# A change to a kernel

A Trainium2 kernel in Tile. Each change is traced through the code before it is run; then its result is given, and at the end why.

## The inputs

From the reference program:

~~~python
D_MODEL = 1024
BATCH = 1
SEQ = 256
DEPTH = 2
HEAD_DIM = 64
A_HEADS = 4
IDX_HEADS = 8
IDX_DIM = 64
DSA_TOPK_MAX = 256
DSA_IDX_SCALE = (IDX_HEADS ** -0.5) * (IDX_DIM ** -0.5)
B_HEADS = 4
MOBA_BLOCK = 256
MOBA_TOPK = 3
MOBA_Q_CHUNK = 64
C_HEADS = 8
Q_BLOCK = 128
D_FF = 2816
ROPE_THETA = 10000.0
RMS_EPS = 1e-6
A_WIDTH = A_HEADS * HEAD_DIM
B_WIDTH = B_HEADS * HEAD_DIM
C_WIDTH = C_HEADS * HEAD_DIM
MIX_WIDTH = A_WIDTH + B_WIDTH + C_WIDTH
IN_SIZES = (A_WIDTH, HEAD_DIM, HEAD_DIM, IDX_HEADS * IDX_DIM, IDX_DIM, IDX_HEADS,
            B_WIDTH, B_WIDTH, B_WIDTH,
            C_WIDTH, C_WIDTH, C_WIDTH, C_HEADS, C_WIDTH)
IN_WIDTH = sum(IN_SIZES)
kernel_name = "hybrid_dsa_moba_fox_macaron"
_drawn_inputs = setup_inputs
def setup_inputs(seed: int = 0) -> dict:
    key = jax.random.key(seed)
    ks = jax.random.split(key, 24)
    def w(k, shape, fan_in):
        return jax.random.normal(k, shape, jnp.float32) * (fan_in ** -0.5)
    def gain(k, shape):
        return 1.0 + 0.05 * jax.random.normal(k, shape, jnp.float32)
    return {
        "x": jax.random.normal(ks[0], (BATCH, SEQ, D_MODEL), jnp.float32),
        "ffn1_norm": gain(ks[1], (DEPTH, D_MODEL)),
        "ffn1_w_gate": w(ks[2], (DEPTH, D_MODEL, D_FF), D_MODEL),
        "ffn1_w_up": w(ks[3], (DEPTH, D_MODEL, D_FF), D_MODEL),
        "ffn1_w_down": w(ks[4], (DEPTH, D_FF, D_MODEL), D_FF),
        "mix_norm": gain(ks[5], (DEPTH, D_MODEL)),
        "w_in": w(ks[6], (DEPTH, D_MODEL, IN_WIDTH), D_MODEL),
        "forget_bias": jax.random.uniform(ks[7], (DEPTH, C_HEADS), jnp.float32, 1.0, 4.0),
        "a_q_norm": gain(ks[8], (DEPTH, HEAD_DIM)),
        "a_k_norm": gain(ks[9], (DEPTH, HEAD_DIM)),
        "b_q_norm": gain(ks[10], (DEPTH, HEAD_DIM)),
        "b_k_norm": gain(ks[11], (DEPTH, HEAD_DIM)),
        "c_q_norm": gain(ks[12], (DEPTH, HEAD_DIM)),
        "c_k_norm": gain(ks[13], (DEPTH, HEAD_DIM)),
        "w_out": w(ks[14], (DEPTH, MIX_WIDTH, D_MODEL), MIX_WIDTH),
        "ffn2_norm": gain(ks[15], (DEPTH, D_MODEL)),
        "ffn2_w_gate": w(ks[16], (DEPTH, D_MODEL, D_FF), D_MODEL),
        "ffn2_w_up": w(ks[17], (DEPTH, D_MODEL, D_FF), D_MODEL),
        "ffn2_w_down": w(ks[18], (DEPTH, D_FF, D_MODEL), D_FF),
    }
def setup_inputs(seed=0):
    import zlib
    import numpy as np
    out = dict(_drawn_inputs(seed))
    spreads = {}
    factors = {'a_q_norm': 6.051,
     'a_k_norm': 5.381,
     'b_q_norm': 6.539,
     'b_k_norm': 7.018,
     'c_q_norm': 6.051,
     'c_k_norm': 5.632}
    for name, (base, spread) in spreads.items():
        noise = np.random.default_rng([zlib.crc32(name.encode()), seed]).standard_normal(out[name].shape)
        drawn = base * np.exp(spread * noise) if base else spread * noise
        out[name] = __import__('jax').numpy.asarray(drawn.astype(out[name].dtype))
    for name, factor in factors.items():
        out[name] = (out[name] * factor).astype(out[name].dtype)
    return out
~~~

## The kernel

This version passes the check below. Parts that the changes do not touch are left out, as marked.

~~~python
import itertools
from contextlib import ExitStack
import numpy as np
import concourse.bass as bass
import concourse.tile as tile
from concourse import mybir
from concourse._compat import with_exitstack
F32 = mybir.dt.float32
F32R = mybir.dt.float32r
I32 = mybir.dt.int32
AF = mybir.ActivationFunctionType
ALU = mybir.AluOpType
AX = mybir.AxisListType
PSUM = bass.MemoryType.PSUM
P = 128
S = 256
D = 1024
KT = D // P
DFF = 2816
NF = DFF // P
DEPTH = 2
HD = 64
TOPK = 64
EPS = 1e-6
NEG = -1e30
IDX_SCALE = (8 ** -0.5) * (64 ** -0.5)
RSQRT_MAGIC = 1597463007.0 - (1 << 22) - (1 << 30)
RAW_BUFS = 5
SPLIT_BUFS = 8
HID_BUFS = 6
DOWN_LAG = 4
OUT_TAIL = 3
AC_ORDER = """
# ... lines 34 to 37 left out
HALVES_AHEAD = 2
WARM = 6
BRIDGE = 3
B_TURN, A_ROPE, B_STEP, A_ROOT, A_TURN, SUMS_STEP, MASK_STEP = 18.5, 19.1, 20, 24, 26.8, 25.3, 28.4
CHUNKS = [
# ... lines 43 to 51 left out
OUT_ORDER = [2, 3, 0, 1, 4, 5, 6, 7]
class Weights:
    def __init__(self, tc, raw_pool, split_pool):
        self.nc = tc.nc
        self.raw_pool, self.split_pool = raw_pool, split_pool
        self.raws, self.units = [], []
        self.raw_tiles, self.split_tiles, self.srcs = {}, {}, {}
        self.left = []
        self.by_hand = 0
        self.n_dma = self.n_raw_done = self.n_split = self.n_low = self.n_used = 0
    def add_raw(self, shape, parts):
        self.raws.append((shape, parts))
        self.left.append(0)
        return len(self.raws) - 1
    def add_unit(self, raw, view, n, shape):
        self.units.append((raw, view, n, shape))
        self.left[raw] += 1
    def issue(self):
        while self.n_dma < len(self.raws) and self.n_dma < self.n_raw_done + RAW_BUFS:
            shape, parts = self.raws[self.n_dma]
            n = shape[0] * shape[1]
            t = self.raw_pool.tile([P, 2048], F32, name="raw", tag="raw")
            self.raw_tiles[self.n_dma] = t[:, :n].rearrange("p (a b) -> p a b", a=shape[0])
            if self.n_dma >= self.by_hand:
                for i in range(len(parts)):
                    self.load(self.n_dma, i)
            self.n_dma += 1
    def load(self, raw, i):
        at, src = self.raws[raw][1][i]
        self.nc.sync.dma_start(self.raw_tiles[raw][at], src)
    def pump(self, count=1, low=None):
        for _ in range(count):
            if self.n_split - self.n_used >= SPLIT_BUFS - 1:
                return
            if self.n_split < len(self.units):
                self.high()
            if self.n_low < self.n_split - (self.n_split < len(self.units)):
                self.low(low)
    def high_tiles(self):
        raw, view, n, shape = self.units[self.n_split]
        src = view(self.raw_tiles[raw])
        h = self.split_pool.tile([P, 1024], F32R, name="wh", tag="wh")
        l = self.split_pool.tile([P, 1024], F32R, name="wl", tag="wl")
        hv = h[:, :n].rearrange("p (a b) -> p a b", a=shape)
        lv = l[:, :n].rearrange("p (a b) -> p a b", a=shape)
        self.split_tiles[self.n_split] = (hv, lv)
        self.srcs[self.n_split] = src
        self.n_split += 1
        return src, hv, lv
    def high(self):
        src, hv, _ = self.high_tiles()
        self.nc.scalar.copy(hv, src)
    def low(self, engine=None):
        hv, lv = self.split_tiles[self.n_low]
        (engine or self.nc.vector).tensor_tensor(lv, self.srcs[self.n_low], hv.bitcast(F32), op=ALU.subtract)
        self.low_done()
    def low_done(self):
        del self.srcs[self.n_low]
        raw = self.units[self.n_low][0]
        self.n_low += 1
        self.left[raw] -= 1
        if self.left[raw] == 0:
            self.n_raw_done += 1
            self.issue()
    def take(self):
        while self.n_low <= self.n_used:
            self.low()
        r = self.split_tiles.pop(self.n_used)
        self.n_used += 1
        return r
@with_exitstack
def kernel_body(ctx: ExitStack, tc: tile.TileContext, x, ffn1_norm, ffn1_w_gate, ffn1_w_up, ffn1_w_down,
# ... lines 124 to 126 left out
    cp = ctx.enter_context(tc.tile_pool(name="cp", bufs=1))
    raw_pool = ctx.enter_context(tc.tile_pool(name="raw", bufs=RAW_BUFS))
    split_pool = ctx.enter_context(tc.tile_pool(name="split", bufs=SPLIT_BUFS))
    xp = ctx.enter_context(tc.tile_pool(name="xp", bufs=1))
    hp = ctx.enter_context(tc.tile_pool(name="hp", bufs=HID_BUFS))
    tp = ctx.enter_context(tc.tile_pool(name="tp", bufs=9))
    sm = ctx.enter_context(tc.tile_pool(name="sm", bufs=4))
    at = ctx.enter_context(tc.tile_pool(name="at", bufs=1))
    pp = ctx.enter_context(tc.tile_pool(name="pp", bufs=4))
    dram = ctx.enter_context(tc.tile_pool(name="dram", bufs=1, space=bass.MemoryType.DRAM))
    psum = ctx.enter_context(tc.tile_pool(name="psum", bufs=4, space=PSUM))
    ctx.enter_context(tc.manual_schedule())
    V, A, G, T = nc.vector, nc.scalar, nc.gpsimd, nc.tensor
    def bank(tag):
        return psum.tile([P, 512], F32, name="ps_" + tag, tag=tag)
    def tmp(n):
        return tp.tile([P, 512], F32, name="tmp", tag="tmp")[:, :n]
    trunk = xp.tile([P, 2, D], F32, name="trunk")
    cst = cp.tile([P, 512], F32, name="cst")
    ident = cp.tile([P, P], F32, name="ident")
    rows, more_rows = tmp(P)[:16], tmp(P)[:32]
    gT = cp.tile([P, 48], F32, name="gT")
    def load_gains(to, g, eng):
        eng.dma_start(to, g.rearrange("l (k p) -> (l k) p", p=P))
    def turn_gains():
        ps = bank("gu")
        T.transpose(ps[:, :16], rows, ident[:16, :16])
        V.tensor_copy(gT[:, 0:16], ps[:, :16])
    ones = cp.tile([P, P], F32, name="ones")
    G.memset(ones, 1.0)
    minus_half = cp.tile([P, 32], F32, name="minus_half")
    G.memset(minus_half, -0.5)
    G.affine_select(out=ident, in_=ones, pattern=[[-1, P]], compare_op=ALU.is_equal, fill=0.0, base=0,
                    channel_multiplier=1)
    def load_x(mp):
        cols = slice(256 * mp, 256 * mp + 256)
        nc.sync.dma_start(trunk[:, :, cols], x[0].rearrange("(t p) d -> p t d", p=P)[:, :, cols])
    load_x(0)
    load_gains(rows, ffn1_norm, nc.scalar)
    A.activation(tmp(P), ones, AF.Exp)
    def head_gains(l):
        gb = cp.tile([P, 6, HD], F32, name="gb", tag="gb")
        for i, g in enumerate((a_q_norm, a_k_norm, b_q_norm, b_k_norm, c_q_norm, c_k_norm)):
            nc.sync.dma_start(gb[:, i], bass.AP(tensor=g.tensor, offset=g.offset + l * HD, ap=[[0, P], [1, HD]]))
        return gb
    W = Weights(tc, raw_pool, split_pool)
    def add_ffn(wg, wu, wd, first=False):
        gsrc, usrc, dsrc = (w.rearrange("(k p) c -> p k c", p=P) for w in (wg, wu, wd))
        rid = {}
        def half(kind, i):
            j = i // 2
            if (kind, j) not in rid:
                if kind == "d":
                    rid[kind, j] = W.add_raw((2, D), [(np.s_[:], dsrc[:, 2 * j:2 * j + 2, :])])
                else:
                    src = gsrc if kind == "g" else usrc
                    src = src[:, :, 256 * j:256 * j + 256]
                    cuts = [np.s_[:]]
                    if first and j < 2:
                        cuts = ([np.s_[:, 0:2], np.s_[:, 2:4], np.s_[:, 4:8]],
                                [np.s_[:, :, 0:P], np.s_[:, :, P:2 * P]])[j]
                    rid[kind, j] = W.add_raw((KT, 256), [(c, src[c]) for c in cuts])
            o = i % 2
            if kind == "d":
                W.add_unit(rid[kind, j], lambda r, o=o: r[:, o:o + 1, :], D, 1)
            elif first and j == 0:
                W.add_unit(rid[kind, j], lambda r, o=o: r[:, 4 * o:4 * o + 4], D, 4)
            else:
                W.add_unit(rid[kind, j], lambda r, o=o: r[:, :, o * P:(o + 1) * P], D, KT)
        for f in range(NF):
            half("g", f)
            half("u", f)
            if f == NF - 1:
                half("d", f - 1 - DOWN_LAG)
            if DOWN_LAG <= f != NF - 2:
                half("d", f - DOWN_LAG)
        for k in range(NF - DOWN_LAG, NF):
            half("d", k)
    def add_mixer(wi, wo):
        isrc = wi.rearrange("(k p) c -> p k c", p=P)
        osrc = wo.rearrange("(k p) c -> p k c", p=P)
        for _, cols in CHUNKS:
            n = sum(c[1] for c in cols)
            for hf in range(2):
                r = W.add_raw((4, n), [(np.s_[:, :, o:o + w], isrc[:, 4 * hf:4 * hf + 4, c:c + w])
                                       for c, w, o in cols])
                for i in range(2):
                    W.add_unit(r, lambda r, i=i: r[:, 2 * i:2 * i + 2, :], 2 * n, 2)
        for j in range(0, 8, 2):
            k0 = OUT_ORDER[j]
            r = W.add_raw((2, D), [(np.s_[:], osrc[:, k0:k0 + 2, :])])
            for i in range(2):
                W.add_unit(r, lambda r, i=i: r[:, i:i + 1, :], D, 1)
    for l in range(DEPTH):
        add_ffn(ffn1_w_gate[l], ffn1_w_up[l], ffn1_w_down[l], l == 0)
        add_mixer(w_in[l], w_out[l])
        add_ffn(ffn2_w_gate[l], ffn2_w_up[l], ffn2_w_down[l])
    W.by_hand = 4
    W.n_raw_done -= RAW_BUFS - 4
    W.issue()
    for m in range(2):
        if m:
            load_x(m)
        for i in range(2):
            W.load(i, m)
    for mp in range(2, 4):
        load_x(mp)
    for i in range(2):
        W.load(i, 2)
    load_gains(more_rows[0:16], mix_norm, nc.sync)
    load_gains(more_rows[16:32], ffn2_norm, nc.sync)
    for m in range(2):
        for i in range(2):
            W.load(2 + i, m)
    W.n_raw_done += RAW_BUFS - 4
    W.issue()
    fb = cp.tile([P, DEPTH, 8], F32, name="fb")
    def load_small():
        nc.sync.dma_start(cst, const)
        nc.sync.dma_start(fb, bass.AP(tensor=forget_bias.tensor, offset=forget_bias.offset,
                                      ap=[[0, P], [8, DEPTH], [1, 8]]))
    tri = cst[:, 0:128]
    future = cst[:, 128:256]
    cs = cst[:, 256:512].rearrange("p (t c) -> p t c", t=2)
    causal = cp.tile([P, 3 * P], F32, name="causal")
    cq = [at.tile([P, 8, HD], F32, name=f"cq{t}", tag=f"cq{t}") for t in range(2)]
    ck = [at.tile([P, 8, HD], F32, name=f"ck{t}", tag=f"ck{t}") for t in range(2)]
    va = [at.tile([P, 8, 65], F32, name=f"va{t}", tag=f"va{t}") for t in range(2)]
    vA = [at.tile([P, HD], F32, name=f"vA{t}", tag=f"vA{t}") for t in range(2)]
    vB = [at.tile([P, 4, HD], F32, name=f"vB{t}", tag=f"vB{t}") for t in range(2)]
    for t in range(2):
        G.memset(va[t][:, :, 64:65], 1.0)
    def mm(o, l, r, start, stop):
        T.matmul(o, l, r, start=start, stop=stop, skip_group_check=True)
    def mm3(o, lhs, rhs, start, stop):
        mm(o, lhs[0], rhs[0], start, False)
        mm(o, lhs[0], rhs[1], False, False)
        mm(o, lhs[1], rhs[0], False, stop)
    def rsqrt(dst, src, per, n, tag):
        y = sm.tile([P, 32], F32, name="y_" + tag, tag="y_" + tag, bufs=1)[:, :n]
        V.tensor_scalar(dst, src, per, EPS, op0=ALU.mult, op1=ALU.add)
        G.tensor_tensor(y, dst, minus_half[:, :n], op=ALU.pow)
        return y
    class Norm:
        def __init__(self, which, l):
            self.col = 16 * which + 8 * l
            self.x = xp.tile([P, KT, 2, S], F32R, name="xhl", tag="xhl")
            self.h, self.l = self.x[:, :, 0], self.x[:, :, 1]
            self.ss = sm.tile([P, 4], F32, name="ss4", tag="ss4")
        def high(self, m, src):
            A.activation(self.h[:, m], src, AF.Copy, scale=gT[:, self.col + m:self.col + m + 1])
        def low(self, m, src):
            V.scalar_tensor_tensor(self.l[:, m], src, gT[:, self.col + m:self.col + m + 1],
                                   self.h[:, m].bitcast(F32), op0=ALU.mult, op1=ALU.subtract)
        def turn(self, mp):
            ps = bank("acc").rearrange("p (m s) -> p m s", m=2)
            for t in range(2):
                for i in range(2):
                    T.transpose(ps[:, i, t * P:(t + 1) * P], trunk[:, t, (2 * mp + i) * P:(2 * mp + i + 1) * P], ident)
            return ps
        def half(self, c):
            ps = [self.turn(2 * c + i) for i in range(2)]
            srcs = [(4 * c + i, ps[i // 2][:, i % 2]) for i in range(4)]
            for m, src in srcs:
                self.high(m, src)
            for m, src in srcs:
                self.low(m, src)
            for t in range(2):
                self.squares(t, c)
        def squares(self, t, c):
            A.activation(tmp(512), trunk[:, t, 512 * c:512 * c + 512], AF.Square,
                         accum_out=self.ss[:, 2 * c + t:2 * c + t + 1])
        def sums(self):
            a = sm.tile([P, 2], F32, name="msq", tag="msq")
            V.tensor_tensor(a, self.ss[:, 0:2], self.ss[:, 2:4], op=ALU.add)
            self.r = rsqrt(a, a, 1.0 / D, 2, "n")
        def broadcast(self, more=False):
            ps = bank("acc")
            for t in range(2):
                T.transpose(ps[:, t * P:(t + 1) * P], self.r[:, t:t + 1].to_broadcast([P, P]), ident)
            if more:
                T.transpose(ps[:, S:S + 32], more_rows, ident[:32, :32])
            self.rb = xp.tile([P, S], F32, name="rb", tag="rb")
            A.copy(self.rb, ps[:, :S])
            if more:
                A.copy(gT[:, 16:48], ps[:, S:S + 32])
    def tokens(o, q, hid, w, start, stop, cols=slice(0, 512)):
        t, c = q % 2, q // 2
        mm3(o, [h[:, t * P:(t + 1) * P] for h in hid], [v[:, 0, 512 * c + cols.start:512 * c + cols.stop] for v in w],
            start, stop)
    def residual(q, ps, factor, cols=slice(0, 512)):
        t, c = q % 2, q // 2
        d = trunk[:, t, 512 * c + cols.start:512 * c + cols.stop]
        V.scalar_tensor_tensor(d, ps, factor, d, op0=ALU.mult, op1=ALU.add)
        return d
    def ffn(norm, nxt, aside=None, first=False):
        hid = {}
        def down(k):
            w = W.take()
            for q in range(4):
                tokens(acc[q], q, hid[k], w, k == 0, False)
            del hid[k]
        def finish(ks):
            ws = [(k, W.take()) for k in ks]
            dst = out[0].rearrange("(t p) d -> p t d", p=P)
            for q in range(4):
                for c in ((0, 512),) if q < 3 else ((0, 256), (256, 512)):
                    c = slice(*c)
                    o = bank("gu")[:, :S] if c.start else acc[q][:, c]
                    if c.start:
                        residual(q, acc[q][:, c], 0.25, c)
                    for k, w in ws:
                        tokens(o, q, hid[k], w, c.start > 0 and k == ks[0], k == ks[-1], c)
                    d = residual(q, o, 0.25, c)
                    at = 512 * (q // 2) + c.start
                    nc.sync.dma_start(dst[:, q % 2, at:at + c.stop - c.start], d)
        class Pair:
            def __init__(self, ws=None):
                self.ws = ws or [[[v[:, k] for k in range(KT)] for v in W.take()] for _ in range(2)]
                self.ps = [bank("gu").rearrange("p (a b) -> p a b", a=2) for _ in range(2)]
            def wide(self, ks):
                for w, ps in zip(self.ws, self.ps):
                    for k in ks:
                        mm(ps, w[0][k], norm.x[:, k], k == 0, False)
            def narrow(self, ks):
                for w, ps in zip(self.ws, self.ps):
                    for k in ks:
                        mm(ps[:, 0], w[1][k], norm.h[:, k], False, k == KT - 1)
            def swapped(self, between):
                for w, ps in zip(self.ws, self.ps):
                    for k in range(KT):
                        mm(ps[:, 0], w[1][k], norm.h[:, k], k == 0, False)
                between()
                for w, ps in zip(self.ws, self.ps):
                    for k in range(KT):
                        mm(ps, w[0][k], norm.x[:, k], False, k == KT - 1)
                return self.ps
            def both(self, ks=range(KT)):
                self.wide(ks)
                self.narrow(ks)
                return self.ps
        def summed(ps):
            o = tmp(S)
            A.copy(o, ps[:, 1])
            V.tensor_tensor(o, ps[:, 0], o, op=ALU.add)
            return o
        def gated(t_):
            V.tensor_tensor(t_, t_, norm.rb, op=ALU.mult)
            th = tmp(S)
            A.activation(th, t_, AF.Tanh, scale=0.5)
            return t_, th
        def hidden(f, t_, th, u, pumps=1):
            late = f >= NF - 2
            V.tensor_tensor(t_, u, t_, op=ALU.mult)
            hh = hp.tile([P, S], F32R, name="hh", tag="hh")
            hl = hp.tile([P, S], F32R, name="hl", tag="hl")
            (V.tensor_copy if late else A.copy)(hh, t_)
            if not late:
                W.pump(pumps)
            V.tensor_tensor(hl, t_, hh.bitcast(F32), op=ALU.subtract)
            if late:
                W.pump(pumps)
            hid[f] = (hh, hl)
        def silu(t_, th):
            V.scalar_tensor_tensor(t_, th, 1.0, t_, op0=ALU.add, op1=ALU.mult)
            V.tensor_tensor(t_, t_, norm.rb, op=ALU.mult)
        def opening():
            low = [W.high_tiles() for _ in range(2)]
            p0, p1 = (Pair([[[v[:, k, f * P:(f + 1) * P] for k in range(4)] for v in (h, l)] for _, h, l in low])
                      for f in range(2))
            def split(i, m, high, E):
                src, h, l = low[i]
                ks = slice(2 * m, 2 * m + 2)
                high(h[:, ks], src[:, ks])
                E.tensor_tensor(l[:, ks], src[:, ks], h[:, ks].bitcast(F32), op=ALU.subtract)
            def wide(i, k):
                for p in (p0, p1):
                    mm(p.ps[i], p.ws[i][0][k], norm.x[:, k], k == 0, False)
            def narrow(i, k):
                for p in (p0, p1):
                    mm(p.ps[i][:, 0], p.ws[i][1][k], norm.h[:, k], False, False)
            def turn(mp):
                ps = []
                for m in (2 * mp, 2 * mp + 1):
                    ps.append(bank("acc")[:, :S])
                    for t in range(2):
                        T.transpose(ps[-1][:, t * P:(t + 1) * P], trunk[:, t, m * P:(m + 1) * P], ident)
                return ps
            def parts(mp, ps):
                for i in range(2):
                    norm.high(2 * mp + i, ps[i])
                for i in range(2):
                    norm.low(2 * mp + i, ps[i])
            def squares(c):
                for t in range(2):
                    norm.squares(t, c)
            xT = turn(0)
            warm_up(BRIDGE)
            for m in range(2):
                ks = (2 * m, 2 * m + 1)
                parts(m, xT)
                split(0, m, G.tensor_copy, V)
                split(1, m, A.copy, G)
                for k in ks:
                    wide(0, k)
                if m:
                    xT = turn(2)
                for k in ks:
                    narrow(0, k)
                if m:
                    squares(0)
                    parts(2, xT)
                xT = turn(2 * m + 1)
                for k in ks:
                    wide(1, k)
                for k in ks:
                    narrow(1, k)
            parts(3, xT)
            for _ in range(2):
                W.low_done()
                W.take()
            src, h, _ = W.high_tiles()
            G.tensor_copy(h, src)
            W.high()
            W.low()
            W.low()
            squares(1)
            high = [W.take() for _ in range(2)]
            for f, p in enumerate((p0, p1)):
                for w, u in zip(p.ws, high):
                    for part, v in zip(w, u):
                        part.extend(v[:, k, f * P:(f + 1) * P] for k in range(4))
            return p0, p1
        lo, hi = range(KT // 2), range(KT // 2, KT)
        if first:
            p0, p1 = opening()
        else:
            p0, p1 = Pair(), Pair()
            p0.wide(lo)
            norm.half(1)
            p0.narrow(lo)
            p1.both(lo)
        W.pump()
        norm.sums()
        (g0, u0), (g1, u1) = p0.both(hi), p1.ps
        W.pump()
        g0, u0 = summed(g0), summed(u0)
        W.pump()
        p1.wide(hi)
        norm.broadcast(first)
        p1.narrow(hi)
        W.pump()
        t_, th = gated(g0)
        if not first:
            W.pump()
        silu(t_, th)
        hidden(0, t_, th, u0, int(not first))
        acc = [bank("acc") for _ in range(4)]
        for f in range(1, NF):
            last = f == NF - 1
            def lagging():
                if DOWN_LAG <= f != NF - 2:
                    down(f - DOWN_LAG - last)
            if f == 1:
                g, u = g1, u1
            elif f % 2:
                g, u = Pair().swapped(lagging)
            else:
                p = Pair()
                p.wide(range(KT))
                lagging()
                p.narrow(range(KT))
                g, u = p.ps
            if last:
                W.pump()
            low_first = first and f == 1
            g = summed(g)
            if low_first:
                W.low()
            if not last:
                u = summed(u)
            t_, th = gated(g)
            if last:
                W.low()
                down(f - DOWN_LAG)
            else:
                if low_first:
                    W.high()
                else:
                    W.pump()
                if f == 1:
                    lagging()
                if f >= DOWN_LAG:
                    W.pump()
            silu(t_, th)
            hidden(f, t_, th, summed(u) if last else u, 3 if last else 1 + (first and f in (2, 3)))
            if f == 4 and first:
                load_small()
            if f == 8 and aside:
                aside()
        ks = list(range(NF - DOWN_LAG, NF))
        return tail(acc, hid, ks, 0.25, nxt) if nxt else finish(ks)
    def tail(acc, rhs, ks, factor, make_norm, late=None):
        nxt = make_norm()
        ws = dict(zip(ks, [W.take() for _ in ks]))
        def part(q, some):
            for k in some:
                tokens(acc[q], q, rhs[k], ws[k], False, k == ks[-1])
        ahead = [0] * 4
        if late:
            part(0, ks[:2])
            part(1, ks[:1])
            late()
            part(1, ks[1:2])
            part(2, ks[:1])
            ahead = [2, 2, 1, 0]
        for q in range(4):
            part(q, ks[ahead[q]:])
            residual(q, acc[q], factor)
            if q == 2:
                nxt.half(0)
        W.pump()
        return nxt
    tab = at.tile([P, 4, 2, 2, HD], F32, name="tab")
    gc = at.tile([P, HD], F32, name="gc")
    gq = at.tile([P, HD], F32, name="gq")
    def mixer_tables(l):
        gb = head_gains(l)
        for i in range(4):
            g = gb[:, i]
            if i % 2 == 0:
                G.tensor_tensor(gq, g, eighth, op=ALU.mult)
                g = gq
            gs = g[:, None, :].to_broadcast([P, 2, HD])
            G.tensor_tensor(tab[:, i, 0], cs[:, :, 0:64], gs, op=ALU.mult)
            G.tensor_tensor(tab[:, i, 1, :, 0:32], cs[:, :, 64:96], gs[:, :, 32:64], op=ALU.mult)
            G.tensor_tensor(tab[:, i, 1, :, 32:64], cs[:, :, 96:128], gs[:, :, 0:32], op=ALU.mult)
        G.tensor_tensor(gc, gb[:, 4], gb[:, 5], op=ALU.mult)
        G.tensor_tensor(gc, gc, eighth, op=ALU.mult)
    eighth = cp.tile([P, HD], F32, name="eighth")
    G.memset(eighth, HD ** -0.5)
    def mixer(l, norm, nxt):
        side, count = [], itertools.count()
        step = [0]
        def at_step(n, fn):
            side.append((n, next(count), fn))
        def run_side():
            due = sorted(x for x in side if x[0] <= step[0])
            for x in due:
                x[2]()
            side[:] = [x for x in side if x[0] > step[0]]
        def heads(ap, n):
            return ap.rearrange("p (h d) -> p h d", h=n)
        def rope(x, ta, tb, E=G):
            n = x.shape[1]
            bc = lambda a: a[:, None, :].to_broadcast([P, n, a.shape[1]])
            b = tp.tile([P, S], F32, name="swapped", tag="swapped", bufs=2)
            b = heads(b[:, :n * HD], n)
            G.tensor_tensor(b[:, :, 0:32], x[:, :, 32:64], bc(tb[:, 0:32]), op=ALU.mult)
            G.tensor_tensor(b[:, :, 32:64], x[:, :, 0:32], bc(tb[:, 32:64]), op=ALU.mult)
            E.tensor_tensor(x, x, bc(ta), op=ALU.mult)
            E.tensor_tensor(x, x, b, op=ALU.add)
        def scale_heads(dst, x, rs):
            n = dst.shape[1]
            wide = x.to_broadcast([P, n, HD]) if x.shape[1] < n else x
            G.tensor_tensor(dst, wide, rs[:, :, None].to_broadcast([P, n, HD]), op=ALU.mult)
        def squares(ps, t, n):
            sq = tmp(64 * n)
            A.activation(sq, ps, AF.Square, scale=norm.r[:, t:t + 1])
            return heads(sq, n)
        def square_sums(ss, sq):
            V.tensor_reduce(ss, sq, axis=AX.X, op=ALU.add)
        def head_rs(ss, n, tag):
            return rsqrt(ss, ss, 1.0 / HD, n, tag)
        def minus(rs, n, tag):
            m = sm.tile([P, 32], F32, name="minus_" + tag, tag="minus_" + tag, bufs=1)[:, :n]
            G.tensor_scalar(m, rs, -1.0, None, op0=ALU.mult)
            return m
        def evac(dst, ps, t, scale=None):
            A.activation(dst, ps, AF.Copy, scale=norm.r[:, t:t + 1])
        def pairs_T(dst, xs):
            n = dst.shape[1]
            for j in range(0, n, 2):
                m = min(2, n - j)
                ps = bank("acc")
                for i in range(m):
                    for t in range(2):
                        T.transpose(ps[:, i * S + t * P:i * S + (t + 1) * P],
                                    xs[t][:, (j + i) * P:(j + i + 1) * P], ident)
                A.copy(dst[:, j:j + m], ps[:, :m * S].rearrange("p (h s) -> p h s", h=m))
        def products(bs, cols, q, k, start):
            for e, b in enumerate(bs):
                rows_ = slice(HD * e, HD * (e + 1))
                mm(b[:, cols], q[rows_], k[rows_], start, True)
        st = {}
        def post_iq(ps):
            rot = [[hp.tile([P, S], F32, name="iqr", tag="hl") for _ in range(2)] for t in range(2)]
            for t in range(2):
                for jj in range(2):
                    evac(rot[t][jj], ps[t][:, jj * S:(jj + 1) * S], t)
                    rope(heads(rot[t][jj], 4), cs[:, t, 0:64], cs[:, t, 64:128], V)
            def turn_iq(jj):
                if jj == 0:
                    st["iqT"] = at.tile([P, 4, S], F32, name="iqT", tag="kT")
                pairs_T(st["iqT"][:, 2 * jj:2 * jj + 2], [rot[t][jj] for t in range(2)])
            for jj in range(2):
                at_step(8 + jj, lambda jj=jj: turn_iq(jj))
        def post_ib(ps):
            ss = sm.tile([P, 2, 4], F32, name="ssbq", tag="ss")
            st["iw"] = at.tile([P, 2, 8], F32, name="iw", tag="iw")
            lf = at.tile([P, 2, 8], F32, name="lf", tag="lf")
            la = at.tile([P, 2, 8], F32, name="la", tag="la")
            small = [at.tile([P, 80], F32, name=f"ix{t}", tag=f"ix{t}") for t in range(2)]
            rot = [hp.tile([P, S], F32, name="bqr", tag="hl") for _ in range(2)]
            ikd = [at.tile([P, 2, HD], F32, name=f"ikd{t}", tag=f"kd{t}") for t in range(2)]
# ... lines 642 to 644 left out
            for t in range(2):
                x = small[t][:, None, 0:64]
                rope(x, cs[:, t, 0:64], cs[:, t, 64:128], V)
                V.tensor_copy(ikd[t], x.to_broadcast([P, 2, HD]))
                V.tensor_tensor(lf[:, t], small[t][:, 72:80], fb[:, l], op=ALU.add)
                V.tensor_scalar(st["iw"][:, t], small[t][:, 64:72], IDX_SCALE, None, op0=ALU.mult)
# ... lines 651 to 655 left out
            def bq_norm():
                for t in range(2):
                    square_sums(ss[:, t], sq[t])
                st["rb"] = minus(head_rs(ss.rearrange("p t h -> p (t h)"), 8, "bq"), 8, "b")
            at_step(10.6, bq_norm)
            def bq_turn():
                st["bqT"] = at.tile([P, 2, S], F32, name="bqT", tag="qs")
                pairs_T(st["bqT"], rot)
            at_step(B_TURN, bq_turn)
            def log_sigmoid():
                A.activation(la, lf, AF.Abs)
                A.activation(la, la, AF.Exp, scale=-1.0)
                A.activation(la, la, AF.Ln, bias=1.0)
                A.activation(small[0][:, 0:1], ones[:, 0:1], AF.Exp)
# ... lines 670 to 672 left out
            st["ikT"] = at.tile([P, 1, S], F32, name="ikT", tag="ikT")
            at_step(10.2, lambda: pairs_T(st["ikT"], [d.rearrange("p a b -> p (a b)") for d in ikd]))
            def index(t):
                n = P * (t + 1)
                per = 4 // (t + 1)
                bs = [[bank("acc") for _ in range(2)] for _ in range(t + 1)]
                for j in range(4):
                    i = j % per
                    products(bs[j // per], slice(i * n, (i + 1) * n), st["iqT"][:, j, t * P:(t + 1) * P],
                             st["ikT"][:, 0, :n], i == 0)
                sc = st["score"][t]
# ... lines 684 to 692 left out
            def index_begin():
                st["score"] = [at.tile([P, P * (t + 1)], F32, name=f"score{t}", tag=f"score{t}") for t in range(2)]
                st["cmask"] = [causal[:, 0:P], causal[:, P:]]
# ... lines 696 to 698 left out
            def topk():
                m8 = [sm.tile([P, 8], F32, name="m8", tag="m8") for t in range(2)]
                for t in range(2):
                    V.max(out=m8[t], in_=st["score"][t])
                for t in range(2):
                    V.match_replace(out=st["score"][t], in_to_replace=m8[t], in_values=st["score"][t],
                                    imm_value=-3e38)
            def amask():
                am = at.tile([P, 3 * P], F32, name="amask", tag="amask")
                V.tensor_scalar(am[:, P:2 * P], st["score"][1][:, 0:P], -2e38, None, op0=ALU.is_gt)
                for t in range(2):
                    V.scalar_tensor_tensor(am[:, 2 * t * P:(2 * t + 1) * P], st["score"][t][:, t * P:(t + 1) * P],
                                           -2e38, future, op0=ALU.is_gt, op1=ALU.max)
                V.tensor_scalar(am, am, NEG, None, op0=ALU.mult)
                st["amask"] = am
# ... lines 714 to 716 left out
            def cumsum():
                b = bank("acc")
                mm(b[:, 0:16], tri, lf.rearrange("p t h -> p (t h)"), True, False)
                mm(b[:, 8:16], ones, lf[:, 0], False, True)
                st["nf"] = at.tile([P, 16], F32, name="nf", tag="nf")
                A.activation(st["nf"], b[:, 0:16], AF.Copy, scale=-1.0)
            def forget_rows():
                b = bank("acc")
                for t in range(2):
                    T.transpose(b[:8, t * P:(t + 1) * P], st["nf"][:, 8 * t:8 * t + 8], ident)
                fT = at.tile([8, 3 * P], F32, name="fT", tag="fT")
                A.copy(fT[:, 0:P], b[:8, 0:P])
                A.copy(fT[:, P:3 * P], b[:8, :S])
                st["fd"] = dram.tile([8, 3 * P], F32, name="fd", tag="fd")
                A.dma_start(st["fd"], fT)
            def mask_tiles():
                m = at.tile([P, 4, 3 * P], F32, name="fmask", tag="kT")
                g = at.tile([P, 2, 3 * P], F32, name="gmask", tag="gmask")
                st["fmask"] = [m[:, 0:2], m[:, 2:4], g]
                spread(m, 0)
                spread(g, 4)
# ... lines 738 to 740 left out
        def spread(m, h):
            rows_ = st["fd"][h:h + m.shape[1]]
            A.dma_start(m, bass.AP(tensor=rows_.tensor, offset=rows_.offset, ap=[[0, P]] + list(rows_.ap)))
        def add_causal(j):
            m = st["fmask"][j].rearrange("p h (b c) -> p h b c", b=3)[:, :, 0:3:2]
            both = causal.rearrange("p (b c) -> p b c", b=3)[:, None, 0:3:2].to_broadcast([P, 2, 2, P])
            G.tensor_tensor(m, m, both, op=ALU.add)
        def post_a(ps):
            ss = sm.tile([P, 2, 5], F32, name="ssa", tag="ss")
            rot = [hp.tile([P, S], F32, name="aqr", tag="hl") for _ in range(2)]
            ak = [at.tile([P, 1, HD], F32, name=f"ak{t}", tag=f"ak{t}") for t in range(2)]
            akd = [at.tile([P, 2, HD], F32, name=f"akd{t}", tag=f"kd{t}") for t in range(2)]
# ... lines 753 to 758 left out
            def a_rope(t):
                rope(heads(rot[t], 4), tab[:, 0, 0, t], tab[:, 0, 1, t])
                rope(ak[t], tab[:, 1, 0, t], tab[:, 1, 1, t])
            for t in range(2):
                at_step(A_ROPE + t, lambda t=t: a_rope(t))
            def a_norm():
                for t in range(2):
                    square_sums(ss[:, t], sq[t])
                rs = head_rs(ss.rearrange("p t h -> p (t h)"), 10, "a")
                for t in range(2):
                    scale_heads(akd[t], ak[t], rs[:, 5 * t + 4:5 * t + 5])
                st["ra"] = minus(rs, 10, "a")
            at_step(A_ROOT, a_norm)
            def a_turn():
                st["aqT"] = at.tile([P, 2, S], F32, name="aqT", tag="qs")
                st["akT"] = at.tile([P, 1, S], F32, name="akT", tag="ikT")
                pairs_T(st["aqT"], rot)
                pairs_T(st["akT"], [d.rearrange("p a b -> p (a b)") for d in akd])
            at_step(A_TURN, a_turn)
        def post_b(ps):
            ss = sm.tile([P, 2, 4], F32, name="ssbk", tag="ss")
            rot = [hp.tile([P, S], F32, name="bkr", tag="hl") for _ in range(2)]
# ... lines 781 to 786 left out
            def bk_norm():
                for t in range(2):
                    square_sums(ss[:, t], sq[t])
                rs = head_rs(ss.rearrange("p t h -> p (t h)"), 8, "bk")
                for t in range(2):
                    x = heads(rot[t], 4)
                    scale_heads(x, x, rs[:, 4 * t:4 * t + 4])
            def bk_turn():
                st["bkT"] = at.tile([P, 2, S], F32, name="bkT", tag="kT")
                pairs_T(st["bkT"], rot)
            at_step(14.8, bk_norm)
            at_step(B_TURN, bk_turn)
            def qk_b(kind, h):
                return st["bqT"][:, h // 2], st["bkT"][:, h // 2]
            run_heads([("B", h) for h in range(4)], qk_b, "acc", lambda i, fn: at_step(B_STEP + i, fn))
        c_ss = at.tile([P, 2, 2, 8], F32, name="c_ss", tag="c_ss")
        def c_sums(i, dst, ps, when):
            sq = []
            for t in range(2):
                evac(dst[t], heads(ps[t], 8), t)
                sq.append(squares(ps[t], t, 8))
            def sums():
                for t in range(2):
                    square_sums(c_ss[:, i, t], sq[t])
            at_step(when, sums)
        def post_ck(ps):
            c_sums(0, ck, ps, 21)
        def post_cq(ps):
            c_sums(1, cq, ps, 25)
            for t in range(2):
                q = cq[t]
                G.tensor_tensor(q, q, gc[:, None, :].to_broadcast([P, 8, HD]), op=ALU.mult)
            def c_norm():
                rs = head_rs(c_ss.rearrange("p i t h -> p (i t h)"), 32, "c")
                for t in range(2):
                    for i, d in enumerate((ck, cq)):
                        x = d[t]
                        scale_heads(x, x, rs[:, 16 * i + 8 * t:16 * i + 8 * t + 8])
            at_step(25.7, c_norm)
        def post_cv(ps):
            for t in range(2):
                evac(va[t][:, :, 0:64], heads(ps[t], 8), t)
        hr = sm.tile([P, 2], F32, name="hr", tag="hr")
        at_step(22.3, lambda: V.tensor_scalar(hr, norm.r, 0.5, None, op0=ALU.mult))
        def post_cg(ps):
            spare = xp.tile([P, 4096], F32, name="spare", tag="xhl")
            st["cT"] = spare[:, :2048].rearrange("p (h c s) -> p h c s", h=4, c=2)
            sg = spare[:, 2048:3072].rearrange("p (t d) -> p t d", t=2)
            st["fmask"].append(spare[:, 3072:3840].rearrange("p (h c) -> p h c", h=2))
            for t in range(2):
                A.activation(sg[:, t], ps[t], AF.Tanh, scale=hr[:, t:t + 1])
            spread(st["fmask"][3], 6)
            for t in range(2):
                G.tensor_scalar(sg[:, t], sg[:, t], 0.5, 0.5, op0=ALU.mult, op1=ALU.add)
            st["add"] = add_causal
            st["sg"] = sg
        def run_heads(hs, qk, tag, emit=None):
            pj, pt, op, sums, bs = {}, {}, {}, {}, {}
            def by_feature(i):
                return hs[i][0] != "C"
            def scores(i):
                kind, h = hs[i]
                if h % 2:
                    return
                q, k = qk(kind, h)
                bs[i], bs[i + 1] = bank(tag), bank(tag)
                for cols, qs, ks in ((slice(0, P), slice(0, P), slice(0, P)),
                                     (slice(P, 3 * P), slice(P, S), slice(0, S))):
                    products((bs[i], bs[i + 1]), cols, q[:, qs], k[:, ks], cols.start == 0)
            def masks(i):
# ... lines 857 to 860 left out
                nm = sm.tile([P, 2], F32, name="nm", tag="nm")
                for t, c in enumerate((slice(0, P), slice(P, 3 * P))):
                    scale = -1.0
                    if kind != "C":
# ... lines 865 to 869 left out
            def exps(i):
                s, nm = pj[i]
                p = pp.tile([P, 3 * P], F32, name="p", tag="p")
                if by_feature(i):
                    sums[i] = sm.tile([P, 2], F32, name="sums", tag="ri")
                for t, c in enumerate((slice(0, P), slice(P, 3 * P))):
                    total = {"accum_out": sums[i][:, t:t + 1]} if i in sums else {}
                    A.activation(p[:, c], s[:, c], AF.Exp, bias=nm[:, t:t + 1], scale=-1.0, **total)
                pj[i] = p
            def divide(i):
                p, r = pj[i], sums.pop(i)
                V.reciprocal(r, r)
                for t, c in enumerate((slice(0, P), slice(P, 3 * P))):
                    V.tensor_scalar(p[:, c], p[:, c], r[:, t:t + 1], None, op0=ALU.mult)
            def flip(i, copy=A.copy):
                b = bank(tag)
                for j in range(3):
                    T.transpose(b[:, j * P:(j + 1) * P], pj[i][:, j * P:(j + 1) * P], ident)
                d = pp.tile([P, 3 * P], F32, name="pT", tag="pT")
                copy(d, b[:, :3 * P])
                pt[i] = d
                del pj[i]
            def values(i):
                kind, h = hs[i]
                e = i % 2
                if by_feature(i):
                    if e == 0:
                        return
                    b = op[i // 2] = bank(tag)[:, :S]
                    ds = [pt.pop(i - 1), pt.pop(i)]
                    for t in range(2):
                        qs = slice(t * P, S)
                        for j, d in enumerate(ds):
                            v = vA[t] if kind == "A" else vB[t][:, h - 1 + j]
                            mm(b[HD * j:HD * (j + 1), qs], v, d[:, 2 * t * P:2 * P + t * P], t == 0, t == 1)
                    return
                d = pt.pop(i)
                b = bank(tag)[:, :130].rearrange("p (t c) -> p t c", t=2)
                v = [va[t][:, h] for t in range(2)]
                mm(b[:, 0], d[:, 0:P], v[0], True, True)
                mm(b[:, 1], d[:, P:2 * P], v[0], False, False)
                mm(b[:, 1], d[:, 2 * P:3 * P], v[1], False, True)
                ri = sm.tile([P, 2], F32, name="ri", tag="ri")
                V.reciprocal(ri, b[:, :, 64])
                if e == 0:
                    op[i // 2] = pp.tile([P, 2, P], F32, name="o", tag="o", bufs=2)
                o = op[i // 2][:, :, e * HD:(e + 1) * HD]
                for t in range(2):
                    V.scalar_tensor_tensor(o[:, t], b[:, t, 0:64], ri[:, t:t + 1],
                                           st["sg"][:, t, h * HD:(h + 1) * HD], op0=ALU.mult, op1=ALU.mult)
            def outT(i):
                kind, h = hs[2 * i]
                k = dict(A=0, B=2, C=4)[kind] + h // 2
                b = o = op.pop(i)
                if not by_feature(2 * i):
                    b = bank(tag)
                    for t in range(2):
                        T.transpose(b[:, t * P:(t + 1) * P], o[:, t], ident)
                if k < 6:
                    hh = hp.tile([P, S], F32R, name="oh", tag="hh")
                    hl = hp.tile([P, S], F32R, name="ol", tag="hl")
                else:
                    both = tp.tile([P, 512], F32R, name="ohl", tag="tmp")
# ... lines 933 to 935 left out
                def low():
                    V.tensor_tensor(hl, b[:, :S], hh.bitcast(F32), op=ALU.subtract)
# ... lines 938 to 947 left out
        for name, cols in CHUNKS:
            n = sum(c[1] for c in cols)
            ps = [bank("gu") for _ in range(2)]
            for u in range(4):
                w = W.take()
                for kk in range(2):
                    k = 2 * u + kk
                    for t in range(2):
                        ts = slice(t * P, (t + 1) * P)
                        mm3(ps[t][:, :n], (norm.h[:, k, ts], norm.l[:, k, ts]), [v[:, kk] for v in w],
                            k == 0, k == KT - 1)
                    if name == "iq" and k == 0:
                        norm.half(1)
                if name == "iq" and u == 1:
                    norm.sums()
                step[0] += 1
                run_side()
                W.pump(2 if name == "iq" else 1)
            posts[name](ps)
        while side:
            step[0] += 1
            run_side()
        acc = [bank("acc") for _ in range(4)]
        def out_halves():
            todo = [(j, 0) for j in range(HALVES_AHEAD)] + [(j, 1) for j in range(HALVES_AHEAD)]
            todo += [(j, hf) for j in range(HALVES_AHEAD, 8 - OUT_TAIL) for hf in range(2)]
            w = {}
            for j, hf in todo:
                if hf == 0:
                    w[j] = W.take()
                for q in (2 * hf, 2 * hf + 1):
                    tokens(acc[q], q, oT[OUT_ORDER[j]], w[j], j == 0, False)
                yield
        halves = out_halves()
        cT = st["cT"]
        def c_T(j, copy, b=None):
            b = bank("gu") if b is None else b
            for c, src in enumerate((cq, ck)):
                for t in range(2):
                    T.transpose(b[:, c * S + t * P:c * S + (t + 1) * P], src[t][:, 2 * j:2 * j + 2], ident)
            copy(cT[:, j], b.rearrange("p (c s) -> p c s", c=2))
        def qk_ac(kind, h):
            if kind == "A":
                return st["aqT"][:, h // 2], st["akT"][:, 0]
            return cT[:, h // 2, 0], cT[:, h // 2, 1]
        hs = [("A", h) for h in range(4)] + [("C", h) for h in range(8)]
        scores, masks, exps, divide, flip, values, outT = run_heads(hs, qk_ac, "gu")
        run = dict(h=lambda i: next(halves), w=lambda i: W.pump(), m=masks, e=exps, d=divide,
                   s=lambda i: scores(2 * i), f=flip, F=lambda i: flip(i, V.tensor_copy),
                   c=lambda i: c_T(i, A.copy, acc[2 + i % 2]), C=lambda i: c_T(i, V.tensor_copy, acc[2 + i % 2]),
# ... lines 998 to 1003 left out
    def before_mixer(l):
        if l == 0:
            V.memset(causal[:, P:2 * P], 0.0)
            for t in range(2):
                V.tensor_scalar(causal[:, 2 * t * P:(2 * t + 1) * P], future, NEG, None, op0=ALU.mult)
        mixer_tables(l)
    warm = bank("gu")
    def warm_up(n, begin=False):
        for i in range(n):
            mm(warm[:, :P], ones, ones, begin and i == 0, i == n - 1)
    warm_up(WARM, True)
    norm = Norm(0, 0)
    turn_gains()
    for l in range(DEPTH):
        norm = ffn(norm, lambda: Norm(1, l), lambda: before_mixer(l), l == 0)
        norm = mixer(l, norm, lambda: Norm(2, l))
        norm = ffn(norm, (lambda: Norm(0, l + 1)) if l + 1 < DEPTH else None)
_INS = ["x", "ffn1_norm", "ffn1_w_gate", "ffn1_w_up", "ffn1_w_down", "mix_norm", "w_in", "forget_bias",
        "a_q_norm", "a_k_norm", "b_q_norm", "b_k_norm", "c_q_norm", "c_k_norm", "w_out",
        "ffn2_norm", "ffn2_w_gate", "ffn2_w_up", "ffn2_w_down"]
def _constants(np):
    inv = (1.0 / np.power(10000.0, np.arange(0, HD, 2, dtype=np.float64) / HD)).astype(np.float32)
    ang = np.arange(S, dtype=np.float32)[:, None] * inv[None, :]
    c, s = np.cos(ang), np.sin(ang)
    rot = np.concatenate([c, c, -s, s], axis=1).astype(np.float32).reshape(2, P, P)
    i = np.arange(P)
    return np.ascontiguousarray(np.concatenate(
        [i[:, None] <= i[None, :], i[None, :] > i[:, None], rot[0], rot[1]], axis=1), dtype=np.float32)
def kernel(**inputs):
# ... lines 1033 to 1037 left out
    for name in _INS + ["const"]:
        a = _constants(np) if name == "const" else np.ascontiguousarray(inputs[name])
        arrays[f"in_{name}_dram"] = a
        args.append(nc.dram_tensor(f"in_{name}_dram", a.shape, mybir.dt.from_np(a.dtype),
                                   kind="ExternalInput").ap())
    args.append(nc.dram_tensor("out_0_dram", (1, S, D), F32, kind="ExternalOutput").ap())
# ... lines 1044 to 1048 left out
~~~

## The check

Each version is built for the chip and then run in the instruction-level simulator with its race detector on. The run must end, and the outputs must be finite and agree with the reference within bounds. A version can fail by a data race, a semaphore race, a deadlock, NaN or inf, wrong values, a read of memory that it has not written, or a refusal by the build. The simulator fills memory that was never written with NaN and refuses most reads of bytes that still belong to an earlier tile. Tile gives a tile its slot at its first write; tiles of one tag take their slots in the order in which the code first writes them, while other ready work may be reordered; a deadlock over slots is found when the kernel is built.

## Change 1, to the kernel above

~~~diff
--- before.py
+++ after.py
@@ -257,7 +257,8 @@
     for t in range(2):
         G.memset(va[t][:, :, 64:65], 1.0)
     def mm(o, l, r, start, stop):
-        T.matmul(o, l, r, start=start, stop=stop, skip_group_check=True)
+        return T.matmul(o, l, r, start=start, stop=stop, skip_group_check=True).ins
+    done = mybir.DependencyInfo(mybir.DependencyClass.Sync, mybir.DependencyReason.DATA)
     def mm3(o, lhs, rhs, start, stop):
         mm(o, lhs[0], rhs[0], start, False)
         mm(o, lhs[0], rhs[1], False, False)
@@ -360,6 +361,23 @@
                 for w, ps in zip(self.ws, self.ps):
                     for k in range(KT):
                         mm(ps, w[0][k], norm.x[:, k], False, k == KT - 1)
+                return self.ps
+            def by_rows(self, between):
+                last = {}
+                for turn in range(2):
+                    for part in range(2):
+                        for k in range(KT):
+                            for e in range(2):
+                                i = e ^ turn
+                                rows_ = slice(HD * e, HD * (e + 1))
+                                o, r = ((self.ps[i], norm.x[rows_, k]), (self.ps[i][:, 0], norm.h[rows_, k]))[part]
+                                first_, last_ = k + part == 0, part and k == KT - 1
+                                ins = mm(o, self.ws[i][part][k][rows_], r, first_ and not turn, bool(last_ and turn))
+                                if turn and first_:
+                                    tc.add_manual_dep(ins, last[i].name, done, reason="bank")
+                                last[i] = ins
+                    if turn == 0:
+                        between()
                 return self.ps
             def both(self, ks=range(KT)):
                 self.wide(ks)
@@ -489,6 +507,8 @@
                     down(f - DOWN_LAG - last)
             if f == 1:
                 g, u = g1, u1
+            elif DOWN_LAG <= f != NF - 2:
+                g, u = Pair().by_rows(lagging)
             elif f % 2:
                 g, u = Pair().swapped(lagging)
             else:
~~~

### Trace

1. The hunks, in order.
   - `mm` now returns `T.matmul(...).ins`; `done` is a Sync/DATA dependency record. No buffer changes.
   - `Pair.by_rows(between)` is new. It writes the pair's two `gu` banks with matmuls of 64 contraction rows, reading `self.ws`, `norm.x` and `norm.h`.
   - In the `ffn` loop, `elif DOWN_LAG <= f != NF - 2` takes `by_rows(lagging)` before the odd/even branches.

2. Which trips take the branch? NF = 22 and DOWN_LAG = 4, so f = 4..19 and 21. Trip 1 uses `g1, u1`; 2, 3 and 20 keep the old branches. At f = 21 `lagging` passes its own test and calls `down(21 - 4 - 1)` = `down(16)`, as it did under `swapped`. `hid[16]` was made at trip 16, and trip 20 skips its lag, so `down(15)` came at trip 19 and `down(16)` is next. After it, `down(17)` is called in the `if last` branch.

3. Does the weight order still match? `Pair()` takes two units (gate, up), then `between()` takes one down unit. The unit list for f = 4 is g, u, d0; for f = 21 it is g, u, d16, d17. Both earlier branches took units in that order too, and `between` is called exactly once, under `if turn == 0`.

4. Operand shapes. `v` is [128, 8, 128], so `self.ws[i][part][k]` is [128, 128] and `[rows_]` makes it [64, 128]. `norm.x[rows_, k]` is [64, 2, 256] and `norm.h[rows_, k]` is [64, 256]. The outputs are [128, 2, 256] (512 fp32, one 2 KiB bank) and [128, 256]. For e = 0 both operands start at partition 0, for e = 1 both at 64, a start the TensorE page of the Trainium skill allows for row tiles. Weights and moving operand are both F32R. Whether float32r has an extra rule at 64 rows the Trainium skill does not say; `products` shows only F32 at partition 64. That stays a small residual risk.

5. Does the arithmetic cover every term once? Turn 0: e = 0 gives i = 0, e = 1 gives i = 1, so gate gets rows 0-63 and up gets rows 64-127. Turn 1: e = 0 gives i = 1, e = 1 gives i = 0, the missing halves. In each turn part 0 adds high weight times (x high, x low) over k = 0..7, and part 1 adds low weight times x high into half 0. Per bank that is 2 x 16 = 32 matmuls, with every row of every k covered. `summed` adds `ps[:, 1]` and `ps[:, 0]` as before. Only the fp32 addition order differs.

6. Flags. `first_` is `k + part == 0`. In turn 0 each bank's first matmul has start true, covers all 512 columns and 128 output partitions, clears the bits and overwrites. Could stale bits survive in a middle trip, say turn 0, part 1, k = 0? `k + part` = 1, so start is false and it adds onto bits set by part 0. In turn 1 `first_ and not turn` is false, so nothing is cleared. Stop is true only at turn 1, part 1, k = 7, once per bank. `between` writes the four `acc` banks, which are separate tiles, so it clears nothing in `gu`.

7. Can two row tiles meet in one bank inside a turn? Turn 0 alternates bank 0 from rows 0-63 with bank 1 from rows 64-127; each bank sees one row tile. Turn 1 likewise, with roles exchanged. `self.ps` holds two live tiles, hence two banks.

8. The turn boundary is the dangerous place: bank 1's last turn-0 writer is row tile 64, and its first turn-1 writer is row tile 0. Tile gives two TensorE instructions queue order only, and the PSUM page of the Trainium skill says different row tiles in one bank collide. The added line is `tc.add_manual_dep(ins, last[i].name, done, reason="bank")`. At turn 1, k = 0, e = 0: i = 1 and `last[1]` is the turn-0, part 1, k = 7 matmul of bank 1. At e = 1: i = 0 and `last[0]` is bank 0's counterpart. `last[i] = ins` is set after the dependency is recorded, so neither points at itself. The dependent instruction comes first and the earlier one is named, and the class is Sync, so a completion wait is asked for rather than mere order.

9. Are the other 15 turn-1 matmuls of each bank safe? They carry no dependency, but matmuls start and complete in program order on TensorE, so they stand behind the waiting one. Earlier turn-0 matmuls completed before `last[i]`. The awaited instruction is earlier on the same queue, so the wait forms no cycle.

10. What of the boundary with the full-row `down` matmuls? They touch `acc` banks only, always with 128 rows. A reused `gu` slot was read by `A.copy` and `V.tensor_tensor` before release, and the new first matmul waits on those readers; a different row shape from an earlier pair cannot still be in flight.

11. Readers. `summed(g)` reads bank 0 after both turns are written. Its last writer is turn 1, part 1, k = 7, and tracking within a tensor is by bank, so the ScalarE read of `ps[:, 1]` does not start beside the narrow writes to `ps[:, 0]`. The up bank is a different bank.

12. Slots. Gate and up weights are now held across `down`. Is a new `wh` or `wl` written in between? `take` may call `low`, which makes the first write of an `lv` whose `hv` is already written; `pump` comes only after `by_rows` returns, and its guard `n_split - n_used >= 7` keeps a new unit off the eight slots in use. `high` writes then wait on matmuls already written in the program, so no cycle forms.

13. Names: `tc`, `done`, `HD`, `KT` and `norm` are all in scope; the loop's `turn` is local to `by_rows`. Other `mm` callers ignore the return value. The left-out lines (parts of `index`, `masks`, `post_a` and others) do not decide this branch.

14. Weighing: no fault was found. The riskiest access is the first turn-1 write into each `gu` bank from the other row tile, closed by the `add_manual_dep` line in Sync class. What remains is whether the builder realises a Sync wait of TensorE on itself and accepts float32r row tiles. The forecast is a pass.

Verdict before the run: it passes the check (chance of passing: 80 in 100).

### Result

The version failed with a data race.

~~~text
PsumBankConflict: PSUM bank conflict (core 0): PE WRITE(ps_gu_501) and the earlier PE WRITE(ps_gu_501) both use PSUM bank 3, partitions 0-31, and nothing orders them: the earlier instruction is PE instruction #189 and engine PE is only synchronized with PE instructions through #125. PSUM collision: two Tensor Engine matmuls from different row tiles (stationary operands at SBUF partitions 64 and 0, tiling mode 64x128) write the same PSUM bank quadrant (partitions 0-127 and 0-127) without ordering. The PE array runs different row tiles of one tiling mode concurrently; on trn2 this is NRT error 1004 (PSUM_COLLISION) at 4 or more fp32 columns per matmul and silently wrong sums at 1-2 columns.
Prior Instruction I-533 :  PE Matmult out=[dt.float32@ps_gu_501_set:[[512, 128], [1, 256]]] in=[dt.float32r@xhl_151_set+265728:[[4096, 64], [1, 256]], dt.float32r@wl_370_set+66432:[[1024, 64], [1, 128]]] start_tensor_calc=False stop_tensor_calc=False tile_size=(64, 128) tile_position=(64, 0) 
Current Instruction I-546 :  PE Matmult out=[dt.float32@ps_gu_501_set:[[512, 128], [1, 512]]] in=[dt.float32r@xhl_151_set:[[4096, 64], [1, 512]], dt.float32r@wh_369_set:[[1024, 64], [1, 128]]] start_tensor_calc=False stop_tensor_calc=False tile_size=(64, 128) tile_position=(0, 0) 
~~~

## Trying a fix

The message pairs I-533, a narrow write to `ps_gu_501` from stationary partition 64, with I-546, a wide write from partition 0. The source offset 265728 is 64 x 4096 + 7 x 512, so I-533 is turn 0, part 1, k = 7, e = 1. Twelve `down` matmuls fill I-534 to I-545, and I-546 opens turn 1 on bank `i = 1`. This is exactly the pair named in `tc.add_manual_dep`, yet PE is synchronized only through PE #125, short of #189. The Sync record therefore produced no completion wait of TensorE on itself, likely because Tile takes queue order as enough. A repair needs a real wait or an explicit drain between turns that covers both banks. A VectorE read of each bank supplies it: it waits for turn 0, and the next write waits for it. The dead `norm.ss` gives scratch space, and bank 0 gets the same cure.

~~~diff
--- before.py
+++ after.py
@@ -259,5 +259,4 @@
     def mm(o, l, r, start, stop):
         return T.matmul(o, l, r, start=start, stop=stop, skip_group_check=True).ins
-    done = mybir.DependencyInfo(mybir.DependencyClass.Sync, mybir.DependencyReason.DATA)
     def mm3(o, lhs, rhs, start, stop):
         mm(o, lhs[0], rhs[0], start, False)
@@ -364,5 +363,4 @@
                 return self.ps
             def by_rows(self, between):
-                last = {}
                 for turn in range(2):
                     for part in range(2):
@@ -373,9 +371,8 @@
                                 o, r = ((self.ps[i], norm.x[rows_, k]), (self.ps[i][:, 0], norm.h[rows_, k]))[part]
                                 first_, last_ = k + part == 0, part and k == KT - 1
-                                ins = mm(o, self.ws[i][part][k][rows_], r, first_ and not turn, bool(last_ and turn))
-                                if turn and first_:
-                                    tc.add_manual_dep(ins, last[i].name, done, reason="bank")
-                                last[i] = ins
+                                mm(o, self.ws[i][part][k][rows_], r, first_ and not turn, bool(last_ and turn))
                     if turn == 0:
+                        for i in range(2):
+                            V.tensor_copy(norm.ss[:, i:i + 1], self.ps[i][:, 0, 0:1])
                         between()
                 return self.ps
~~~

Each copy overlaps bytes written in both turns, so Tile must order PE to VectorE and VectorE back to PE for both banks. `norm.sums()` has already consumed `norm.ss`, so no live value or new slot is touched. The copies precede `between()`, and turn 0 does not depend on its `low` work, so no cycle forms. `finish` already reads columns of `acc[3]` that no matmul with stop true has written. Remaining risks are a second row-tile conflict elsewhere and float32r at 64 rows; both look small. Chance of passing: 86 in 100.

The patched version passed the check.

The pass confirms that a VectorE read of each bank between the turns gives the order that the Sync record did not; the patched version was not run on a chip. The patch cures the fault and keeps the row halves. It also adds order: turn 1 waits for the two copies and for what stands before them on VectorE, and any `low` work that `between()` puts there stands behind those copies, which wait for turn 0. `mm` still returns an `.ins` that nothing uses.

## Why change 1 failed

Different row tiles of one tiling mode writing one PSUM bank in the same 32-partition quadrant need more than queue order: the message and the PSUM page of the Trainium skill say so. Before the change every pair matmul used all 128 rows, one row tile, so queue order was enough.

Harm on a chip is unclear. Row-tile collisions are real, but twelve full-row matmuls stand between this pair, and matmuls start and complete in program order, so its overlap is unlikely.

The trace in hindsight. Step 8 went wrong. It found the right pair and rule, then held that "the class is Sync, so a completion wait is asked for rather than mere order". What was asked for was taken as what is emitted. Step 8 itself had said that Tile gives two TensorE instructions queue order only, and both ends of the printed dependency are results of `T.matmul`, with no other engine between them. That should have kept the question open; step 14 called the access closed by that line, named the doubt and still forecast a pass. Step 9 then stood the other turn-1 matmuls "behind the waiting one", which did not wait. In the patched version that matmul waits for VectorE, so the argument of step 9 applies.

Step 12 is also loose: `n_split - n_used` does not count units already taken, so the guard does not protect the gate and up weights held across `down`. What protects them is the slot release, which depends on their readers. Steps 5 and 7 hold.

To carry over. Where matmuls of different row tiles of one tiling mode write one PSUM bank in the same 32-partition quadrant, check that a semaphore wait or an explicit drain really separates them: a Sync dependency with TensorE at both ends gave no wait here, while a chain through a second engine did.
